# A change to a kernel

A Trainium2 kernel in raw Bass. Each change is traced through the code before it is run; then its result is given, and at the end why.

## The inputs

From the reference program:

~~~python
D_MODEL = 2048
BATCH = 1
SEQ = 256
DEPTH = 1
DEC_BATCH = 8
DEC_SEQ = 8
PAST_LEN = 256
PAGE_SIZE = 128
F32 = jnp.float32
N_META = 16
RMS_EPS = 1e-6
M_H = 4
M_DK = 128
M_DV = 256
M_CHUNK = 64
F_BIAS_INIT = 3.0
A_H = 8
A_DH = 128
IDX_H = 16
IDX_D = 64
TOPK_MAX = 256
Q_BLOCK = 128
REL_BUCKETS = 32
REL_MAX_DIST = 128
PEER_H = 8
PEER_DQ = 256
N_KEYS = 128
N_EXPERTS = N_KEYS * N_KEYS
PEER_TOPK = 16
PEER_BLOCK = 128
IN_SPLITS = (M_H * M_DK, M_H * M_DK, M_H * M_DV, M_H * M_DV, M_H, M_H,
             A_H * A_DH, A_H * A_DH, A_H * A_DH, IDX_H * IDX_D, IDX_D, IDX_H)
P_IN = sum(IN_SPLITS)
MIX = M_H * M_DV + A_H * A_DH
kernel_name = 'mlstm_dsa_peer_hybrid_step'
_drawn_inputs = setup_inputs
def setup_inputs(seed: int = 0) -> dict:
    key = jax.random.key(seed)
    ks = jax.random.split(key, 24)
    n_pages = PAST_LEN // PAGE_SIZE
    n_used = DEC_BATCH * n_pages
    n_pool = n_used + max(1, n_used // 4)
    def nrm(k, shape, s):
        return jax.random.normal(k, shape, F32) * s
    page_table = jax.random.permutation(ks[8], n_pool)[:n_used].reshape(DEC_BATCH, n_pages).astype(jnp.int32)
    return {
        'x_prompt': nrm(ks[0], (BATCH, SEQ, D_MODEL), 1.0),
        'x_sample': nrm(ks[1], (DEC_BATCH, DEC_SEQ, D_MODEL), 1.0),
        'cache_k': nrm(ks[2], (DEPTH, n_pool, PAGE_SIZE, A_H, A_DH), 1.0),
        'cache_v': nrm(ks[3], (DEPTH, n_pool, PAGE_SIZE, A_H, A_DH), 1.0),
        'cache_kidx': nrm(ks[4], (DEPTH, n_pool, PAGE_SIZE, IDX_D), 1.0),
        'state_C': nrm(ks[5], (DEPTH, DEC_BATCH, M_H, M_DK, M_DV), 0.1),
        'state_n': nrm(ks[6], (DEPTH, DEC_BATCH, M_H, M_DK), 0.1),
        'state_m': nrm(ks[7], (DEPTH, DEC_BATCH, M_H), 1.0),
        'page_table': page_table,
        'meta_tokens': nrm(ks[9], (N_META, D_MODEL), 1.0),
        'rel_bias': nrm(ks[10], (REL_BUCKETS, A_H), 0.5),
        'final_norm_g': 1.0 + nrm(ks[11], (D_MODEL,), 0.02),
        'norm1_g': 1.0 + nrm(ks[12], (DEPTH, D_MODEL), 0.02),
        'w_in': nrm(ks[13], (DEPTH, D_MODEL, P_IN), D_MODEL ** -0.5),
        'b_i': nrm(ks[14], (DEPTH, M_H), 0.1),
        'b_f': F_BIAS_INIT + nrm(ks[15], (DEPTH, M_H), 0.1),
        'mh_norm_g': 1.0 + nrm(ks[16], (DEPTH, M_H * M_DV), 0.02),
        'w_out': nrm(ks[17], (DEPTH, MIX, D_MODEL), MIX ** -0.5),
        'norm2_g': 1.0 + nrm(ks[18], (DEPTH, D_MODEL), 0.02),
        'peer_wq': nrm(ks[19], (DEPTH, D_MODEL, PEER_H * PEER_DQ), D_MODEL ** -0.5),
        'peer_k1': nrm(ks[20], (DEPTH, PEER_H, N_KEYS, PEER_DQ // 2), (PEER_DQ // 2) ** -0.5),
        'peer_k2': nrm(ks[21], (DEPTH, PEER_H, N_KEYS, PEER_DQ // 2), (PEER_DQ // 2) ** -0.5),
        'peer_u': nrm(ks[22], (DEPTH, N_EXPERTS, D_MODEL), D_MODEL ** -0.5),
        'peer_v': nrm(ks[23], (DEPTH, N_EXPERTS, D_MODEL), PEER_H ** -0.5),
    }
def setup_inputs(seed=0):
    import zlib
    import numpy as np
    out = dict(_drawn_inputs(seed))
    spreads = {}
    factors = {'final_norm_g': 8.423, 'b_f': 8.0, 'mh_norm_g': 3.107, 'norm2_g': 3.274}
    for name, (base, spread) in spreads.items():
        noise = np.random.default_rng([zlib.crc32(name.encode()), seed]).standard_normal(out[name].shape)
        drawn = base * np.exp(spread * noise) if base else spread * noise
        out[name] = __import__('jax').numpy.asarray(drawn.astype(out[name].dtype))
    for name, factor in factors.items():
        out[name] = (out[name] * factor).astype(out[name].dtype)
    return out
~~~

## The kernel

This version passes the check below. Parts that the changes do not touch are left out, as marked.

~~~python
from contextlib import ExitStack
import numpy as np
import concourse.bass as bass
from concourse import mybir
ALU = mybir.AluOpType
ACT = mybir.ActivationFunctionType
F32 = mybir.dt.float32
I32 = mybir.dt.int32
U32 = mybir.dt.uint32
FR = mybir.dt.float32r
AX_X = mybir.AxisListType.X
P = 128
D = 2048
KC = D // P
# ... lines 15 to 20 left out
AH, DH = 8, 128
IH, ID = 16, 64
TOPK_P = 64
PAST, PAGE = 256, 128
TOPK_S = (PAST + ST) // 4
KS = PAST + ST
QW = AH * ST // 2
QG = AH // 2 * (QW + ST)
HS = TS // 2
NK = 128
PH, PK = 8, 16
BUCKETS = 32
EPS = 1e-6
NEG = -1.0e30
GONE = -3.0e38
C_MQ, C_MK, C_MV, C_MO = 0, 512, 1024, 2048
C_IG, C_FG = 3072, 3076
C_AQ, C_AK, C_AV, C_IQ, C_IK, C_IW = 3080, 4104, 5128, 6152, 7176, 7240
J_MQ, J_MK, J_MV, J_MO, J_AQ, J_AK, J_AV, J_IQ = 0, 4, 8, 16, 24, 32, 40, 48
NJ = 56
TILES = NJ + 2
SLOTS = [*range(J_IQ, J_IQ + 8)]
for pair in range(2):
    SLOTS += [J_MQ + 2 * pair, J_MQ + 2 * pair + 1, J_MK + 2 * pair, J_MK + 2 * pair + 1, *range(J_MV + 4 * pair, J_MV + 4 * pair + 4)]
SLOTS += [*range(J_MO, J_MO + 8), *range(J_AQ, J_IQ)]
HEAD_FIRST = 18
IX_FIRST = 34
NO_META = {*range(J_MQ, J_MQ + 4), *range(J_MO, J_MO + 8), *range(J_AQ, J_AQ + 8), *range(J_IQ, J_IQ + 8)}
NAT = [(0, 128), (128, 128), (256, 16), (TP, TS)]
XTILES = [(0, 128), (128, 128), (256, 80)]
# ... lines 51 to 57 stand in the diff
SEEN = (META + P, TP)
SINCE = (0, 112, 240)
SCORE_AT = (0, 256, 400, 416)
SAMPLE_ORDER = (0, 4, 1, 5, 2, 6, 3, 7)
SAMPLE_BANK = {0: 0, 1: 0, 4: 1, 5: 1, 2: 2, 3: 2, 6: 3, 7: 3}
HD = 1024
HSTEPS = 6
SOONER = 6
POINTS_B = 2 * KC + 3 + 4 + 2 * KC + 1 + 8
LD = 256
SMALL_LOADS = 11
SM = 100
IROWS = MH + IH
def bucket_of(rel):
    rel = np.maximum(rel, 0)
    half = BUCKETS // 2
    nf = np.maximum(rel, 1).astype(np.float32)
    scale = np.float32(np.log(128 / half))
    large = half + (np.log(nf / np.float32(half)).astype(np.float32) / scale * np.float32(BUCKETS - half)).astype(np.int32)
    return np.where(rel < half, rel, np.minimum(large, BUCKETS - 1))
def head_row_at(h):
    return QW * (h // 2) + ST * (h % 2)
def constants():
    p = np.arange(P)
    out = {}
    out["ident"] = np.eye(P)
    out["ones"] = np.ones((P, P))
    out["iota"] = np.tile(np.arange(P), (P, 1))
    s = np.arange(TP)
    out["causal_p"] = np.stack([np.where(s[None] <= META + 128 * i + p[:, None], 0, NEG) for i in range(2)], 1).reshape(P, -1)
# ... lines 88 to 104 left out
    at, packed, col = {}, [], 0
    for name, a in out.items():
        at[name] = (col, a.shape)
# ... lines 108 to 110 left out
def plan_jobs():
# ... lines 112 to 114 left out
    early = [(key, n % 8) for n, key in enumerate(jobs)] + [(("gcols",), 4), (("bias", 0), 5), (("bias", 1), 6)] + [(("bt", h), 4 + h % 4) for h in range(AH)]
# ... lines 116 to 134 left out
    jobs = early + [(key, n % 8) for n, key in enumerate(jobs)]
# ... lines 136 to 142 left out
    jobs += [(("sO",), 6), (("sT2",), 5)]
# ... lines 144 to 147 left out
    jobs += [(("wq", 0, 0), 0), (("wq", 0, 1), 1), (("qt", 0, 0), 4), (("pS", 0, 0), 6), (("qt", 0, 1), 5), (("wq", 0, 2), 2), (("wq", 0, 3), 3),
             (("pS", 0, 1), 7), (("qt", 0, 2), 0), (("qt", 0, 3), 1), (("pS", 0, 2), 2), (("pS", 0, 3), 3)]
    jobs += pair_jobs("wo") + [(("xt", t, q), q) for t in (1, 2) for q in range(4)]
    jobs += pair_jobs("wq") + query_jobs(1) + query_jobs(2) + [(("gf", d), d) for d in range(4)]
    order, home, turn, used = {}, {}, {}, [0] * 8
    for n, (key, b) in enumerate(jobs):
        order[key], home[key], turn[key] = n, b, used[b]
        used[b] += 1
    return order, home, turn
def build(nc, a, o, consts, const_at):
# ... lines 158 to 160 left out
    def at(name, offset, shape, dt=F32):
        return nc.alloc_sbuf_tensor_at(name, shape, dt, offset=base + offset, align_bytes=4)
    def sem(name):
        return ctx.enter_context(nc.semaphore(name))
    UV_DR = a["peer_uv"]
    ROUNDS = [PH * PK, PH * PK, PH * PK // 2]
    FIRST = [0, PH * PK, 2 * PH * PK]
    TOTAL = sum(ROUNDS)
    COLS = [P, P, TS]
    def tile_of(r):
        t = 0 if r < FIRST[1] else 1 if r < FIRST[2] else 2
        return t, r - FIRST[t]
    APART = tuple(range(3, PH * PK - 4, 4))
    NEW = 124
    SLOT, USE = [], []
    for r in range(TOTAL):
        SLOT.append(r % NG if r < NEW else NG if r == NEW else SLOT[r - NG - 1])
        USE.append(SLOT[:r].count(SLOT[r]))
    def sums_by(r):
        return r + 1 - sum(1 for n in APART if n <= r)
    def row_used(eng, r):
        if r in APART:
            eng.wait_ge(S["apart_done"], APART.index(r) + 1)
        else:
            eng.wait_ge(S["acc_done"], sums_by(r))
    def rounds_by(point):
        return min(point, POINTS_B) * 3 // 2 + max(0, point - POINTS_B)
    def full_read(eng, n):
        part, k = n // KC, n % KC
        if k == KC - 1:
            take(eng, (("wo", "wq")[part], 0, 3))
        else:
            eng.wait_ge(S["wk_used"], (KC - 1) * part + k + 1)
    def raw_row(n):
# ... lines 195 to 200 stand in the diff
                n = KC * part + k
                if n >= NF:
                    full_read(sp, n - NF)
                sp.dma_start(raw_row(n)[:], w[P * k:P * k + P, :]).then_inc(wf_in[n % NF], 16)
        def weight_rows(w, part):
            for f, k in ((f, k) for f in range(2) for k in range(KC)):
# ... lines 207 to 222 stand in the diff
        full_rows(a["w_out"][0], 0, range(1))
        sp.wait_ge(S["knew_done"], SB)
        full_rows(a["w_out"][0], 0, range(1, 3))
        take(sp, ("sL", SB - 1))
        full_rows(a["w_out"][0], 0, range(3, 6))
        xp = a["x_prompt"][0]
        yp, ys = o["y_prompt"][0], o["y_sample"].rearrange("b t d -> (b t) d")
        take(sp, ("sP", SB - 1))
        full_rows(a["w_out"][0], 0, range(6, KC // 2))
        evacuated(sp, ("sT2",))
        sp.dma_start(h1[0][:], xp[0:P]).then_inc(S["xr_in"], 16)
        full_rows(a["w_out"][0], 0, range(KC // 2, KC))
        broadcast(g2, a["norm2_g"][0], "g2_in")
# ... lines 236 to 244 stand in the diff
        sp.dma_start(gf[0:1, :], row.rearrange("(a n) -> a n", a=1)).then_inc(S["gf_in"], 16)
        for t in range(2):
            sp.wait_ge(S["y_done"], t + 1)
            out(yp[P * t:P * t + P], h1[t][:])
        for d in range(4):
            part = slice(512 * d, 512 * d + 512)
            sp.wait_ge(S["y_done"], 3 + d)
            out(ys[:, part], h1[2][0:TS, part])
    def tail_tensor(pe, open_bank, close, flip):
        def add_rows(r):
            t, j = tile_of(r)
            w = COLS[t]
            if r in APART:
                return
            if j == 0:
                if t == 0:
                    banks_idle(pe, ("pS", 0, 3), range(4, 8))
                elif t == 1:
# ... lines 263 to 282 stand in the diff
            evacuated(pe, ("sO",))
            for c in range(AH // 2):
                mm = flip(b[:, c * P:(c + 1) * P], outS[:, c * DH:(c + 1) * DH], P)
            close(mm)
        def query(t, q, what):
            b = open_bank((what, t, q))
            evacuated(pe, (("wq" if what == "qt" else "qt"), t, q))
            for n in range(4):
                part = slice((4 * q + n) * P, (4 * q + n + 1) * P)
                if what == "qt":
                    mm = flip(b[:, n * P:(n + 1) * P], qqn[t][:, part], P)
                else:
                    mm = pe.matmul(b[:, n * P:(n + 1) * P], x2T[t][:, 4 * q + n, :], kT12[:, 4 * q + n, :], start=True, stop=True)
            close(mm)
        def first_query(k):
            if k == KC - 4:
                query(0, 0, "qt")
            elif k == KC - 3:
                pe.wait_ge(S["keys_in"], 16)
                query(0, 0, "pS")
            elif k == KC - 2:
                query(0, 1, "qt")
        def product(part, lhs, beside):
            key = ("wo", "wq")[part % 2]
            if part < 2:
                outs = [open_bank((key, 0, d)) for d in range(4)]
                if part == 0:
                    pe.wait_ge(S["lhs_lo"], 1)
                def cell(k, d):
                    n = KC * part + k
                    pe.wait_ge(S["wk_lo"], n + 1)
                    cols = slice(512 * d, 512 * d + 512)
                    pe.matmul(outs[d][:], lh[:, k, :], wfh[n % NH][:, cols], start=(k == 0), stop=False)
                    pe.matmul(outs[d][:], ll[:, k, :], wfh[n % NH][:, cols], start=False, stop=False)
                    mm = pe.matmul(outs[d][:], lh[:, k, :], wfl[n % NF][:, cols], start=False, stop=(k == KC - 1))
                    if k == KC - 1:
                        close(mm)
                    elif d == 3:
                        mm.then_inc(S["wk_used"], 1)
                for k in range(KC - 4):
                    if part and k % 4 == 0:
                        evacuated(pe, ("xt", 0, k // 4))
                    for d in range(4):
                        cell(k, d)
                    if k == 0 and part == 0:
                        sample_turn()
                if part:
                    evacuated(pe, ("xt", 0, 3))
                for d in range(2):
                    for k in range(KC - 4, KC - 1):
                        cell(k, d)
                for d in range(2):
                    cell(KC - 1, d)
                for k in range(KC - 4, KC):
                    for d in (2, 3):
                        cell(k, d)
                    if part and k < KC - 1:
                        beside(k)
                return
            for f in range(2):
                outs = [[open_bank((key, t, 2 * f + d)) for d in range(2)] for t in (1, 2)]
                for k in range(KC):
                    kept = part == 2 and k in HELD
                    if kept:
# ... lines 347 to 354 stand in the diff
                            if k == KC - 1:
                                close(mm)
                    if k < KC - 1 and not kept:
                        mm.then_inc(S["wk_used"], 1)
                    beside()
        def project(g, beside):
            tiles = ((0,), (1, 2))[g]
            if g:
                pe.wait_ge(S["mix_dup"], 1)
            product(2 * g, (mixB, mix2), beside)
            for _ in range(3):
                beside()
            for t in tiles:
                for q in range(4):
                    b = open_bank(("xt", t, q))
                    pe.wait_ge(S["x2n_done"], 4 * t + q + 1)
                    for n in range(4):
                        mm = flip(b[:, n * P:(n + 1) * P], x2n[t][:, (4 * q + n) * P:(4 * q + n + 1) * P], P)
                    close(mm)
                    if q % 2:
                        beside()
            if g == 0:
                product(1, (), first_query)
                for q, what in ((1, "pS"), (2, "qt"), (3, "qt"), (2, "pS"), (3, "pS")):
                    query(0, q, what)
                return
            evacuated(pe, ("xt", tiles[-1], 3))
            product(2 * g + 1, [x2T[t] for t in tiles], beside)
            beside()
            for t in tiles:
# ... lines 385 to 403 left out
    def weight_high(act, n):
        act.wait_ge(wf_in[n % NF], 16 * (n // NF + 1))
        if n >= NH:
            full_read(act, n - NH)
        nc.scalar.copy(wfh[n % NH][:], raw_row(n)[:]).then_inc(S["wk_hi"], 1)
    def weight_low(dve, n):
        dve.wait_ge(S["wk_hi"], n + 1)
        nc.vector.tensor_tensor(wfl[n % NF][:], raw_row(n)[:], wfh[n % NH][:].bitcast(F32), ALU.subtract).then_inc(S["wk_lo"], 1)
    def tail_scalar(act, link):
        def exp_gate(t, h):
            act.wait_ge(S["best_done"], PH * t + h + 1)
            nc.scalar.activation(gate[t][:, h, :], gate[t][:, h, :], ACT.Exp, accum_out=gsum[t][:, h:h + 1]).then_inc(S["gate_exp"], 1)
        def row_squares(t):
            w = COLS[t]
            row_used(act, FIRST[t] + ROUNDS[t] - 1)
            for d in range(4):
                ins = nc.scalar.activation(h1[t][0:w, 512 * d:512 * d + 512], accs[t][d][0:w, :], ACT.Square, accum_out=ssq[0:w, d:d + 1])
# ... lines 421 to 423 left out
            act.wait_ge(S["sums_ms"], t + 1)
            nc.scalar.activation(ssq[0:w, 0:1], ssq[0:w, 0:1], ACT.Sqrt).then_inc(S["sums_rms"], 1)
        def one_gelu(r):
            t, j = tile_of(r)
            act.wait_ge(S["dot_done"], r + 1)
            dot = dots[t % 2][:, j:j + 1]
            weight = gate[t][:].rearrange("p h k -> p (h k)") if t < 2 else gate2[:]
            nc.scalar.activation(dot, dot, ACT.Gelu).then_inc(S["gelu_done"], 1)
            if t < 2:
                act.wait_ge(S["gate_done"], PH * t + j // PK + 1)
            else:
                act.wait_ge(S["c_rows"], 1)
            act.wait_ge(S["gelu_done"], r + 1)
            nc.scalar.activation(dot, dot, ACT.Copy, scale=weight[:, j:j + 1]).then_inc(S["weight_done"], 1)
            if r not in APART:
                n = sums_by(r) - 1
                if n >= ND:
                    act.wait_ge(S["acc_done"], n - ND + 1)
                act.wait_ge(S["weight_done"], r + 1)
                src = ident if t < 2 else ident2[:]
                nc.scalar.activation(diag[n % ND][:, 0:COLS[t]], src, ACT.Copy, scale=dot).then_inc(S["diag_done"], 1)
            if t and j == 0:
                row_squares(t - 1)
            if t and j == 1:
                row_root(t - 1)
        def evacuate(key, dst):
            b = take(act, key)
            give(nc.scalar.copy(dst, b[:] if len(dst.shape) == 2 else b[:].rearrange("p (n w) -> p n w", n=4)), key)
        def project(g, beside):
            tiles = ((0,), (1, 2))[g]
            def squares_of(t, d):
                evacuated(act, ("wo", t, d))
                part = slice(512 * d, 512 * d + 512)
                return nc.scalar.activation(x2n[t][:, part], h1[t][:, part], ACT.Square, accum_out=nst[t][:, d:d + 1])
            if g == 0:
                for n in range(3, KC):
                    weight_high(act, n)
                nc.scalar.activation(nst[0][:, 6:7], ident[:, 0:1], ACT.Sqrt)
                for d in range(2):
                    squares_of(0, d)
                for n in range(KC, KC + 2):
                    weight_high(act, n)
                for d in range(2, 4):
                    ins = squares_of(0, d)
                ins.then_inc(S["norm_sq"], 1)
            else:
                for f in range(2):
                    for _ in range(KC):
                        beside()
                    take(act, ("wo", 2, 2 * f + 1))
                    for t in tiles:
                        for d in range(2):
                            ins = squares_of(t, 2 * f + d)
                ins.then_inc(S["norm_sq"], 1)
            beside()
            act.wait_ge(S["norm_ms"], g + 1)
            for t in tiles:
                ins = nc.scalar.activation(nst[t][:, 4:5], nst[t][:, 4:5], ACT.Sqrt)
            ins.then_inc(S["norm_rms"], 1)
            beside()
            beside()
            for t in tiles:
                for q in range(4):
                    if g:
                        evacuate(("xt", t, q), x2T[t][:, 4 * q:4 * q + 4, :])
                    else:
                        b = take(act, ("xt", 0, q))
# ... lines 491 to 493 left out
            if g == 0:
                for n in range(KC + 2, 2 * KC):
                    weight_high(act, n)
                for q, what in ((0, "wq"), (1, "wq"), (0, "qt"), (0, "pS"), (1, "qt"), (2, "wq"), (3, "wq"),
                                (1, "pS"), (2, "qt"), (3, "qt"), (2, "pS"), (3, "pS")):
                    if what == "wq":
# ... lines 500 to 503 left out
            else:
                for f in range(2):
# ... lines 506 to 509 left out
                    for t in tiles:
                        for d in range(2 * f, 2 * f + 2):
                            evacuate(("wq", t, d), qqn[t][:, 512 * d:512 * d + 512])
# ... lines 513 to 536 left out
        nc.scalar.activation(nst[0][:, 6:7], ident[:, 0:1], ACT.Sqrt)
        row_squares(2)
        row_root(2)
    def tail_pool(pool):
        take(pool, ("wq", 0, 3))
        for t in range(3):
# ... lines 543 to 545 left out
            for j in range(ROUNDS[t]):
# ... lines 547 to 549 left out
                if r == NEW:
                    take(pool, ("pS", 2, 3))
                    pool.wait_ge(S["x2n_done"], 12)
                elif r > NEW:
                    row_used(pool, r - NG - 1)
                elif r >= NG:
                    row_used(pool, r - NG)
                nc.gpsimd.indirect_dma_start(out=rows_in[SLOT[r]][:], out_offset=None, in_=UV_DR,
                                             in_offset=bass.IndirectOffsetOnAxis(ap=ids[:, j:j + 1], axis=0)).then_inc(row_in[SLOT[r]], 16)
    def tail_vector(dve, link):
# ... lines 560 to 572 left out
        def head_step(t, h, u):
# ... lines 574 to 578 left out
            elif u == 2:
# ... lines 580 to 582 left out
            elif u == 3:
# ... lines 584 to 588 left out
            elif u == 4:
# ... lines 590 to 605 left out
        def row_mean(t):
# ... lines 607 to 609 left out
            nc.vector.tensor_scalar(ssq[0:w, 0:1], yst[0:w, 0:1], 1.0 / D, EPS, ALU.mult, ALU.add).then_inc(S["sums_ms"], 1)
        def row_out(t):
# ... lines 612 to 616 left out
            for d in range(4):
                part = slice(512 * d, 512 * d + 512)
                ins = nc.vector.scalar_tensor_tensor(h1[t][0:w, part], accs[t][d][0:w, :], yst[0:w, 1:2], gf[0:w, part], ALU.mult, ALU.mult)
                if t == 2 or d == 3:
                    ins.then_inc(S["y_done"], 1)
        def one_dot(r):
            t, j = tile_of(r)
            dve.wait_ge(row_in[SLOT[r]], 16 * (USE[r] + 1))
            u = rows_in[SLOT[r]][:, 0:D]
            nc.vector.tensor_tensor_reduce(u, u, x2n[t][:], 1.0, 0.0, ALU.mult, ALU.add, dots[t % 2][:, j:j + 1]).then_inc(S["dot_done"], 1)
        def apart(r):
            n = APART.index(r)
            dve.wait_ge(S["weight_done"], r + 1)
            if n:
                dve.wait_ge(S["apart_done"], n)
            nc.vector.scalar_tensor_tensor(h1[0][:], rows_in[SLOT[r]][:, D:2 * D], dots[0][:, r:r + 1], h1[0][:], ALU.mult, ALU.add).then_inc(S["apart_done"], 1)
# ... lines 633 to 638 left out
        def project(g, beside):
            tiles = ((0,), (1, 2))[g]
            def add_input(t, d):
                part = slice(512 * d, 512 * d + 512)
                b = take(dve, ("wo", t, d))
                give(nc.vector.tensor_tensor(h1[t][:, part], h1[t][:, part], b[:], ALU.add), ("wo", t, d))
# ... lines 645 to 649 left out
            dve.wait_ge(S["xr_in"], 48 if g else 16)
# ... lines 651 to 665 left out
            for t in tiles:
                link(nc.vector.tensor_reduce(nst[t][:, 5:6], nst[t][:, 0:4], AX_X, ALU.add))
                ins = nc.vector.tensor_scalar(nst[t][:, 4:5], nst[t][:, 5:6], 1.0 / D, EPS, ALU.mult, ALU.add)
# ... lines 669 to 672 left out
            for t in tiles:
                link(nc.vector.reciprocal(nst[t][:, 5:6], nst[t][:, 4:5]))
                for q in range(4):
                    part = slice(512 * q, 512 * q + 512)
                    nc.vector.scalar_tensor_tensor(x2n[t][:, part], h1[t][:, part], nst[t][:, 5:6], g2[:, part], ALU.mult, ALU.mult).then_inc(S["x2n_done"], 1)
                if t == 1:
                    beside()
            if g == 0:
                for q in range(4):
                    b = take(dve, ("xt", 0, q))
                    dve.wait_ge(S["lhs_hi"], q + 2)
                    give(nc.vector.tensor_tensor(ll[:, 4 * q:4 * q + 4, :], b[:].rearrange("p (n w) -> p n w", n=4),
# ... lines 685 to 691 left out
        def samples_twice():
            evacuated(dve, ("sT2",))
            link(nc.vector.tensor_tensor(ident2[:], ident[:, 0:TS], ident[:, TS:P], ALU.add))
# ... lines 695 to 698 left out
        dve.wait_ge(S["x2n_done"], 4)
# ... lines 700 to 703 left out
        def beside():
            point[0] += 1
            last = min(rounds_by(point[0]), TOTAL)
# ... lines 707 to 709 left out
            while done[0] < last or step:
                r, done[0] = done[0], min(done[0] + 1, last)
                if r < last:
                    one_dot(r)
                    if r - 1 in APART:
                        apart(r - 1)
                if done[0] == last:
# ... lines 717 to 719 left out
                if r < last:
# ... lines 721 to 729 left out
    with ctx:
        NC0 = 3 * P
        c0 = at("c0", 0, [P, NC0])
        ident, ones, iota = c0[:, 0:P], c0[:, P:2 * P], c0[:, 2 * P:3 * P]
# ... lines 734 to 739 left out
        xnat = at("xnat", PR, [P, 3, D])
# ... lines 741 to 747 left out
        g1 = at("g1", 8192, [P, D])
        squares = at("squares", 16384, [P, D])
        grow = at("grow", 6016, [56, P])
        xnh = at("xnh", NR + 512, [P, KC, T], FR)
        xnl = at("xnl", WR + 33024, [P, KC, T], FR)
        wh = [at(f"wh{s}", NR + 22016 + 8192 * s, [P, KC, P], FR) for s in range(2)]
        wl = [at(f"wl{s}", WR + s * 16384, [P, KC, LD], FR) for s in range(2)]
# ... lines 755 to 805 left out
        cout = at("cout", HK + 8224, [P, DV])
        kwz = at("kwz", HK + 9248, [TS, SB, DK])
        qz = at("qz", HK + 13344, [P, SB, TS // 2 + ST])
        hnorm = [at(f"hnorm{s}", HK + 14624 + 1024 * s, [P, DV]) for s in range(2)]
        hnormS = at("hnormS", HK + 16672, [TS, DV])
        AV = PR + J_AV * CH
        relu = [at(f"relu{s}", AV + 6400 + s * 1088, [P, TP]) for s in range(3)]
        TS0 = NR + 33088
        natk = [at(f"natk{s}", WR + s * 2048, [P, 512]) for s in range(8)]
        nki = at("nki", WR + 20992, [P, 4, ID])
        bt = at("bt", 8192, [P, AH, BTW])
        logit = [at(f"logit{s}", PR + 1088 * s, [P, TP]) for s in range(3)]
        probT = [at(f"probT{s}", PR + 3264 + s * 1536, [P, 3, P]) for s in range(2)]
        iqz = at("iqz", WR + 24640, [P, SB, P])
        kiT = at("kiT", PR + 22976, [P, SB, KS])
        reluS = at("reluS", WR, [P, SB, KS])
        wz = at("wz", TS0, [P, SB * (TS + ST)])
        kT = [at(f"kT{s}", o_, [P, AH, KS]) for s, o_ in enumerate((NR, 113408, PR + 14528))]
        pz = at("pz", 96768, [P, 2, AH, 2 * HS - ST])
        vpage = [at(f"vpage{s}", o_, [P, 2, AH * DH]) for s, o_ in enumerate((PR + 6336, NR + 8448, PR + 22976, PR + 14528))]
        values_at = lambda b: vpage[3 if b == SB - 1 else b % 3]
        pzn = at("pzn", NR + 38400, [TS, AH, TS])
        newS = at("newS", NR + 40448, [P, TS])
        same8 = at("same8", NR + 40704, [TS, SB])
        qpad = at("qpad", 100352, [P, NQ, 2 * QG])
        scoreS = at("scoreS", 134752, [TS, KS])
        keepS = at("keepS", TS0 + 2304, [TS, KS])
        biasS = at("biasS", 133696, [P, KS])
        top8S = at("top8S", TS0 + 3360, [P, 8])
        logitS = [at(f"logitS{s}", AV + 2304 + s * 1056, [P, KS]) for s in range(2)]
# ... lines 836 to 851 stand in the diff
        best = at("best", TK + 128, [P, 2, PK])
        besti = at("besti", TK + 256, [P, 2, PK], U32)
        bestf = at("bestf", TK + 384, [P, 2, PK])
        place = at("place", TK + 512, [P, 2, PK], U32)
        placef = at("placef", TK + 640, [P, 2, PK])
        slot = at("slot", TK + 768, [P, 2, PK])
        cand = at("cand", TK + 896, [P, PK * PK])
        equal = at("equal", TK + 1920, [P, PK, PK])
        gsum = [at(f"gsum{n}", TK + 2944 + 32 * n, [P, PH]) for n in range(3)]
        ssq = at("ssq", TK + 3040, [P, 4])
        yst = at("yst", TK + 3056, [P, 4])
        nst = [at(f"nst{n}", TK + 3072 + 32 * n, [P, 8]) for n in range(3)]
        ident2 = at("ident2", TK + 3168, [P, TS])
        gf = at("gf", WR + 33024, [P, D])
        mix2 = at("mix2", 128512, [P, KC, P])
        x2n = [at(f"x2n{n}", 154368 + 8192 * n, [P, D]) for n in range(3)]
        x2T = [at(f"x2T{n}", o_, [P, KC, P]) for n, o_ in enumerate((178944, WR + 33024 + 8192, 128512))]
        qqn = [at(f"qqn{n}", o_, [P, D]) for n, o_ in enumerate((187136, 178944, 187136))]
        sc = [at(f"sc{n}", o_, [P, 2 * PH, NK]) for n, o_ in enumerate((187136, 178944, 187136))]
        kT12 = at("kT12", 195328, [P, 2 * PH, NK])
        g2 = at("g2", 203520, [P, D])
        expert = [at(f"expert{n}", 2048 + 512 * n, [P, PH * PK], I32) for n in range(3)]
        gate = [at(f"gate{n}", 3584 + 512 * n, [P, PH, PK]) for n in range(3)]
        dots = [at(f"dots{n}", 5120 + 512 * n, [P, PH * PK]) for n in range(2)]
        expert2 = at("expert2", small, [P, PH * PK // 2], I32)
        gate2 = at("gate2", small + 256, [P, PH * PK // 2])
        bank = [ctx.enter_context(nc.psum_tensor(f"bank{i}", [P, 512], F32)) for i in range(8)]
        accs = [bank[4:8], bank[0:4], bank[4:8]]
        rb_dram = nc.dram_tensor("rb_dram", (AH, RW), F32).ap()
        bank_free = [sem(f"bank_free{i}") for i in range(8)]
        mm_ready = sem("mm_ready")
        S = {n: sem(n) for n in (
            "const_in", "ki_sent", "v_sent", "m_sent", "small_in", "x_in0", "x_in1", "x_in2", "g1_in", "mean_done", "rms_done",
            "gate_rows", "bhot_in", "bt_in", "act_step", "vec_step", "square", "square_used",
            "rnorm_sqrt", "rnorm_done", "xn_done", "xnh_done", "xnl_done", "w_hi", "w_lo", "w_in0", "w_in1",
            "proj_mm", "proj_lo", "proj_hi", "gates", "gates_ln", "rows_done", "rows_exp",
            "decay_done", "decay_raw", "exp_step", "den", "var", "mk_copied", "mix_done", "ssq", "rms", "cout_sent", "c_in", "c_sent",
            "head_zero", "kwz_done", "natk_sent0", "natk_sent1", "out_sent", "row_sent", "relu_used", "logit_done",
            "exp_done", "prob_done", "iqz_zero", "iqz_done", "ki_in", "iqz_half", "sO_done", "pz_zero", "knew_done", "wz_done", "keepS_done",
            "qpad_zero", "qpad_done", "k_in0", "k_in1", "k_in2", "v_in0", "v_in1", "v_in2", "v_in_last", "logitS_done", "expS_done", "probS_done",
            "best_done", "gate_exp", "e_done", "wk_used", "wk_hi", "wk_lo", "lhs_hi", "lhs_lo", "xr_in", "g2_in", "keys_in", "norm_sq", "norm_ms", "norm_rms",
            "x2n_done", "mix_dup", "c_rows",
# ... lines 894 to 900 stand in the diff
            return bank[HOME[key]]
        def give(ins, key):
            return ins.then_inc(bank_free[HOME[key]], 1)
        def evacuated(eng, key):
            eng.wait_ge(bank_free[HOME[key]], TURN[key] + 1)
        def banks_idle(eng, key, which=range(8)):
            for b in which:
                n = sum(1 for k in JOB if HOME[k] == b and JOB[k] <= JOB[key])
                if n > 0:
                    eng.wait_ge(bank_free[b], n)
        def tile_width(n):
            return SM if n == 1 else P
        def tile_tokens(n):
            return META if n >= 2 and SLOTS[n - 2] in NO_META else 0
        def evacuated_by(n):
            return ("proj_lo", 2 * (n // 4) + n % 4) if n % 4 < 2 else ("proj_hi", 2 * (n // 4) + n % 4 - 1)
        scale_k = float(DK) ** -0.5
        scale_a = float(DH) ** -0.5
        scale_i = float(ID) ** -0.5 * float(IH) ** -0.5
        block = ctx.enter_context(nc.Block())
        outs_sent = [0]
        @block.sync
        def _(sp):
            def out(dst, src):
                outs_sent[0] += 1
                sp.dma_start(dst, src).then_inc(S["out_sent"], 16)
            def load_block(b):
                if b >= 2:
                    sp.wait_ge(S["proj_mm"], 2 * b - 3)
                if b == 0:
# ... lines 931 to 937 left out
            xp, xs, mt = a["x_prompt"][0], a["x_sample"].rearrange("b t d -> (b t) d"), a["meta_tokens"]
            sp.dma_start(xnat[0:META, 0, :], mt).then_inc(S["x_in0"], 16)
            sp.dma_start(xnat[META:P, 0, :], xp[0:P - META]).then_inc(S["x_in0"], 16)
            g = a["norm1_g"][0]
            sp.dma_start(g1[:], bass.AP(tensor=g.tensor, offset=g.offset, ap=[[0, P], [1, D]])).then_inc(S["g1_in"], 16)
            sp.dma_start(xnat[:, 1, :], xp[P - META:2 * P - META]).then_inc(S["x_in1"], 16)
            sp.dma_start(xnat[0:META, 2, :], xp[2 * P - META:SEQ]).then_inc(S["x_in2"], 16)
# ... lines 945 to 973 left out
            for b in range(5, TILES // 2):
# ... lines 975 to 986 left out
                elif part == 1 and 0 <= h < MH:
# ... lines 988 to 1014 left out
            for i, (_, w_) in enumerate(NAT):
                sp.dma_start(rows_out("kidx", i), nki[0:w_, i, :]).then_inc(S["ki_sent"], 16)
            for i, (_, w_) in enumerate(NAT):
# ... lines 1018 to 1055 left out
        def _(pe):
# ... lines 1057 to 1062 left out
            def flip(out_, in_, rows):
                return pe.transpose(out_, in_, ident[0:rows, 0:rows])
# ... lines 1065 to 1085 left out
            def head_rows(h):
# ... lines 1087 to 1098 left out
                for f in range(2):
                    b = open_bank(("nV", h, f))
                    for j, (c, w) in enumerate(NAT):
                        mm = flip(b[0:w, j * P:(j + 1) * P], projT[:, J_MV + 2 * h + f, c:c + w], P)
                    close(mm)
            def head_sums(h):
                b = open_bank(("nK", h))
                for j, (c, w) in enumerate(NAT):
# ... lines 1107 to 1122 left out
                for q in range(SB // 2):
                    for n in range(2):
                        at_ = n * SB // 2 * (TS // 2 + ST) + q * TS // 2
                        pe.matmul(halves_[n], wide[:, at_:at_ + TS // 2], C0[:, n * SB // 2 + q, :], start=(q == 0), stop=False, skip_group_check=True)
                for n in range(2):
                    mm = pe.matmul(halves_[n], gatedS[:, TS // 2 * n:TS // 2 * n + TS // 2], mv_nat[0:TS, 3, :], start=False, stop=True, skip_group_check=True)
                close(mm)
            def head_states(h):
                pe.wait_ge(S["kwz_done"], h + 1)
                for n, q in enumerate(SAMPLE_ORDER):
# ... lines 1133 to 1158 left out
            for i, (_, w) in enumerate(XTILES):
# ... lines 1160 to 1168 left out
            for n in range(1, TILES):
# ... lines 1170 to 1173 left out
                if n == HEAD_FIRST - 2:
# ... lines 1175 to 1177 left out
                    for j, (c, w) in enumerate(NAT):
                        mm = flip(b[0:w, MH * j:MH * j + MH], crow[:, c:c + w], MH)
                    for j, (c, w) in enumerate(NTILES):
# ... lines 1181 to 1207 left out
            for i, (c, w) in enumerate(NAT):
                mm = flip(b[0:w, ID * i:ID * i + ID], ikT[0:ID, c:c + w], ID)
            close(mm)
            for i, (c, w) in enumerate(NAT):
# ... lines 1212 to 1260 left out
            heads_out = open_bank(("sO",))
# ... lines 1262 to 1264 left out
            def sample_logits(q):
# ... lines 1266 to 1269 left out
                for e in range(2):
                    for g in range(AH // 2):
                        cell = 2 * (QW + ST) * g + QW * e
                        pe.matmul(b[QW * g:QW * g + QW, 0:KS], qpad[:, q % NQ, cell:cell + QW], kT[q % 3][:, 2 * g + e, :],
                                  start=(e == 0), stop=False, skip_group_check=True)
            def sample_mask(q):
                b = bank[HOME["sL", q]]
                pick = const("pick_b")[:, q * QW:q * QW + QW]
                for g in range(AH // 2):
                    mm = pe.matmul(b[QW * g:QW * g + QW, 0:KS], pick, keepS[:], start=False, stop=True, skip_group_check=True)
# ... lines 1280 to 1283 left out
            for q in range(SB + 2):
# ... lines 1285 to 1288 left out
                if q >= 2:
# ... lines 1290 to 1296 left out
                    for four in range(AH // 4):
                        for g in range(2):
                            for h in range(4 * four, 4 * four + 4):
                                mm = pe.matmul(head_tokens(h, half), pz[:, g, h, since:since + HS], values_at(n)[:, g, h * DH:(h + 1) * DH],
                                               start=(n == 0 and g == 0 and four == 0), stop=False, skip_group_check=True)
# ... lines 1302 to 1312 left out
            for half in range(2):
                for h in range(AH):
                    mm = pe.matmul(head_tokens(h, half), pzn[:, h, HS * half:HS * half + HS], av_nat[0:TS, 3, h * DH:(h + 1) * DH],
                                   start=False, stop=True, skip_group_check=True)
# ... lines 1317 to 1319 left out
        def _(act):
# ... lines 1321 to 1325 left out
            def row_square(i):
                w = XTILES[i][1]
                act.wait_ge(S[f"x_in{i}"], (32, 16, 32)[i])
                nc.scalar.activation(squares[0:w, :], xnat[0:w, i, :], ACT.Square, accum_out=rms1[0:w, i:i + 1]).then_inc(S["square"], 1)
# ... lines 1330 to 1374 left out
            def head_squares(h):
                b = take(act, ("nK", h))
                nc.scalar.mul(mk_nat[:], b[0:TS, 3 * P:4 * P], scale_k).then_inc(S["mk_copied"], 1)
                for i in range(2):
                    b = take(act, ("mN", h, i))
                    nc.scalar.activation(hst[:, i:i + 1], b[:, DV:DV + 1], ACT.Abs).then_inc(S["den"], 1)
                    nc.scalar.activation(hnorm[i][:], b[:, 0:DV], ACT.Square, accum_out=hst[:, 3 + i:4 + i]).then_inc(S["ssq"], 1)
                b = take(act, ("sN", h))
                nc.scalar.activation(hst[0:TS, 2:3], b[0:TS, DV:DV + 1], ACT.Abs).then_inc(S["den"], 1)
                nc.scalar.activation(hnormS[:], b[0:TS, 0:DV], ACT.Square, accum_out=hst[0:TS, 5:6]).then_inc(S["ssq"], 1)
# ... lines 1385 to 1393 left out
            nc.scalar.activation(rms1[:, 5:6], ident[:, 0:1], ACT.Sqrt)
# ... lines 1395 to 1400 left out
            for n in range(1, TILES + 2):
# ... lines 1402 to 1412 left out
                elif n == 9:
# ... lines 1414 to 1416 left out
                elif HEAD_FIRST < n <= HEAD_FIRST + 4 * MH and (n - HEAD_FIRST) % 4 == 1:
# ... lines 1418 to 1420 left out
                elif HEAD_FIRST < n <= HEAD_FIRST + 4 * MH and (n - HEAD_FIRST) % 4 == 2:
                    head_squares((n - HEAD_FIRST - 2) // 4)
                elif n == 38:
# ... lines 1424 to 1427 left out
            for i, (_, w) in enumerate(NAT):
                ins = nc.scalar.copy(nki[0:w, i, :], b[0:w, ID * i:ID * i + ID])
            give(ins, ("natki",))
            for i, (_, w) in enumerate(NAT):
# ... lines 1432 to 1434 left out
            for i in range(2):
                for h in range(AH + 3):
                    if h < AH:
                        k = i * AH + h
                        act.wait_ge(S["logit_done"], k + 1)
                        nc.scalar.activation(logit[k % 3][:, 0:SEEN[i]], logit[k % 3][:, 0:SEEN[i]], ACT.Exp, bias=st[:, k % 2:k % 2 + 1], scale=-1.0,
                                             accum_out=st[:, 2 + k % 2:3 + k % 2]).then_inc(S["exp_done"], 1)
# ... lines 1442 to 1459 left out
            for q in range(SB + 1):
                if q < SB:
                    act.wait_ge(S["logitS_done"], q + 1)
                    nc.scalar.activation(logitS[q % 2][:], logitS[q % 2][:], ACT.Exp, bias=stS[:, q % 2:q % 2 + 1],
                                         accum_out=stS[:, 2 + q % 2:3 + q % 2]).then_inc(S["expS_done"], 1)
# ... lines 1465 to 1473 left out
            b = take(act, ("sO",))
            give(nc.scalar.copy(outS[:], b[:]), ("sO",))
# ... lines 1476 to 1526 left out
        def _(dve):
# ... lines 1528 to 1532 left out
            def row_scale(i):
# ... lines 1534 to 1536 left out
                nc.vector.tensor_scalar(r, r, 1.0 / D, EPS, ALU.mult, ALU.add).then_inc(S["mean_done"], 1)
# ... lines 1538 to 1630 left out
            def head_states(h):
                for g, pair in enumerate(((0, 1), (4, 5), (2, 3), (6, 7))):
# ... lines 1633 to 1655 left out
            for n in range(1, TILES + 2):
# ... lines 1657 to 1666 left out
                elif n == 3:
                    gate_inputs()
                elif n == 5:
# ... lines 1670 to 1673 left out
                elif n == 6:
                    scans([(TP + ST * q, ST, m0[:, q:q + 1]) for q in range(SB)])
                elif n == 7:
                    gate_rows()
                elif 10 < n <= 10 + AH // 2:
# ... lines 1679 to 1681 left out
                elif 48 <= n < 56:
# ... lines 1683 to 1686 left out
                elif n == HEAD_FIRST - 1:
# ... lines 1688 to 1690 left out
                    for j, (_, w) in enumerate(NAT):
                        nc.vector.tensor_copy(ccol[0:w, j, :], b[0:w, MH * j:MH * j + MH])
                    for j, (_, w) in enumerate(NTILES):
# ... lines 1694 to 1700 left out
                elif HEAD_FIRST < n <= HEAD_FIRST + 4 * MH:
# ... lines 1702 to 1716 left out
            for i, (_, w) in enumerate(NAT):
# ... lines 1718 to 1765 left out
            link(nc.vector.tensor_reduce(same8[:], ident[0:TS, 0:TS].rearrange("p (b t) -> p b t", t=ST), AX_X, ALU.add))
            for q in range(SB + 1):
                if q == 2:
                    dve.wait_ge(S["lhs_hi"], 1)
                    nc.vector.tensor_tensor(ll[:], mixA[:], lh[:].bitcast(F32), ALU.subtract).then_inc(S["lhs_lo"], 1)
# ... lines 1771 to 1795 left out
OUTS = [("y_prompt", (1, SEQ, D)), ("y_sample", (SB, ST, D)),
# ... lines 1797 to 1800 left out
def kernel(**inputs):
# ... lines 1802 to 1814 left out
    small = np.zeros((D, SM), w.dtype)
# ... lines 1816 to 1823 left out
    rows = arrays["in_x_sample"].reshape(TS, D)
    arrays["in_x_twice"] = np.concatenate([rows, rows], 0)
    a["x_twice"] = nc.dram_tensor("in_x_twice", (2 * TS, D), F32, kind="ExternalInput").ap()
# ... lines 1827 to 1840 left out
~~~

## The check

Each version is built for the chip and then run in the instruction-level simulator with its race detector on. The run must end, and the outputs must be finite and agree with the reference within bounds. A version can fail by a data race, a semaphore race, a deadlock, NaN or inf, wrong values, a read of memory that it has not written, or a refusal by the build. The simulator fills memory that was never written with NaN and refuses most reads of bytes that still belong to an earlier tile.

## Change 1, to the kernel above

~~~diff
--- before.py
+++ after.py
@@ -51,7 +51,7 @@
 NTILES = [(0, 128), (128, 128), (256, 64)]
 BTW = 400
 RW = 528
-NG, ND, NW, NF, NH = 4, 4, 6, 7, 4
+NG, ND, NW, NF, NH = 5, 4, 4, 7, 4
 NQ = 3
 HELD = (KC - 2, KC - 1)
 RING = KC - len(HELD)
@@ -195,6 +195,17 @@
         return held[HELD.index(n)] if n in HELD else wf[n % NF]
     def ring_row(part, f, k):
         return RING * f + k if part == 2 else 2 * RING + KC * f + k
+    def half_home(r):
+        n = r - 2 * RING
+        return (r % NW, r // NW) if n < 0 else ((2, 3, 4, 5)[n % NW], n // NW + (RING // 2 if n % NW < 2 else 0))
+    def half_read(eng, r):
+        n = r - 2 * RING
+        if n < 0:
+            eng.wait_ge(S["wk_used"], 2 * (KC - 1) + r + 1)
+        elif n % KC == KC - 1:
+            take(eng, ("wq", 2, 2 * (n // KC) + 1))
+        else:
+            eng.wait_ge(S["wk_used"], 2 * (KC - 1) + 2 * RING + n - n // KC + 1)
     def tail_sync(sp, out):
         def full_rows(w, part, rows_=range(KC)):
             for k in rows_:
@@ -207,16 +218,21 @@
                 if part == 2 and k in HELD:
                     continue
                 r = ring_row(part, f, k)
-                last = r - NW - 2 * RING
-                if r < NW:
-                    full_read(sp, 2 * KC - 1)
-                elif last < 0:
-                    sp.wait_ge(S["wk_used"], 2 * (KC - 1) + r - NW + 1)
-                elif last % KC == KC - 1:
-                    take(sp, ("wq", 2, 2 * (last // KC) + 1))
+                n = r - 2 * RING
+                if r < 2:
+                    take(sp, ("sO",))
+                elif r < NW:
+                    full_read(sp, 2 * KC - 6)
+                elif n in (2, 3):
+                    sp.wait_ge(S["x2n_done"], 12)
                 else:
-                    sp.wait_ge(S["wk_used"], 2 * (KC - 1) + 2 * RING + last - last // KC + 1)
-                sp.dma_start(wk[r % NW][:], w[P * k:P * k + P, HD * f:HD * f + HD]).then_inc(wk_in[r % NW], 16)
+                    half_read(sp, r - 2 if n in (0, 1) else r - NW)
+                s = half_home(r)[0]
+                sp.dma_start(wk[s][:], w[P * k:P * k + P, HD * f:HD * f + HD]).then_inc(wk_in[s], 16)
+                if r == NW - 1:
+                    take(sp, ("wq", 0, 3))
+                    sp.dma_start(h1[1][:], xp[P:2 * P]).then_inc(S["xr_in"], 16)
+                    sp.dma_start(h1[2][:], a["x_twice"]).then_inc(S["xr_in"], 16)
         def broadcast(dst, src, done):
             sp.dma_start(dst[:], bass.AP(tensor=src.tensor, offset=src.offset, ap=[[0, P], [1, D]])).then_inc(S[done], 16)
         sp.wait_ge(S["qpad_done"], SB)
@@ -236,9 +252,6 @@
         full_rows(a["peer_wq"][0], 1, range(KC // 2))
         sp.dma_start(kT12[:], a["keys"].rearrange("d (n k) -> d n k", n=2 * PH)).then_inc(S["keys_in"], 16)
         full_rows(a["peer_wq"][0], 1, range(KC // 2, KC))
-        take(sp, ("wq", 0, 3))
-        sp.dma_start(h1[1][:], xp[P:2 * P]).then_inc(S["xr_in"], 16)
-        sp.dma_start(h1[2][:], a["x_twice"]).then_inc(S["xr_in"], 16)
         weight_rows(a["w_out"][0], 2)
         weight_rows(a["peer_wq"][0], 3)
         row = a["final_norm_g"]
@@ -263,20 +276,19 @@
                     banks_idle(pe, ("gf", 3), range(4))
                 elif t == 2:
                     pe.wait_ge(S["y_done"], 1)
+            if t and j == 0:
+                for d in range(4):
+                    pe.matmul(accs[t][d][0:w, :], ident[:, 0:w], h1[t][:, 512 * d:512 * d + 512], start=True, stop=False, skip_group_check=True)
             pe.wait_ge(S["diag_done"], sums_by(r))
             pe.wait_ge(row_in[SLOT[r]], 16 * (USE[r] + 1))
             last = j == ROUNDS[t] - 1
-            if t == 0:
-                residual = {ROUNDS[0] - 3: (0,), ROUNDS[0] - 2: (1,), ROUNDS[0] - 1: (2, 3)}.get(j, ())
-                if residual:
-                    pe.wait_ge(S["apart_done"], len(APART))
-            else:
-                residual = (j - 1,) if 1 <= j <= 4 else ()
-            for d in residual:
-                pe.matmul(accs[t][d][0:w, :], ident[:, 0:w], h1[t][:, 512 * d:512 * d + 512], start=False, stop=False, skip_group_check=True)
+            if t == 0 and last:
+                pe.wait_ge(S["apart_done"], len(APART))
+                for d in range(4):
+                    pe.matmul(accs[t][d][0:w, :], ident[:, 0:w], h1[t][:, 512 * d:512 * d + 512], start=False, stop=False, skip_group_check=True)
             for d in range(4):
                 mm = pe.matmul(accs[t][d][0:w, :], diag[(sums_by(r) - 1) % ND][:, 0:w], rows_in[SLOT[r]][:, D + 512 * d:D + 512 * d + 512],
-                               start=(j == 0), stop=last, skip_group_check=True)
+                               start=(r == 0), stop=last, skip_group_check=True)
             mm.then_inc(S["acc_done"], 1)
         def sample_turn():
             b = open_bank(("sT2",))
@@ -347,8 +359,9 @@
                         weights = [held[HELD.index(k)][:, HD * f + 512 * d:HD * f + 512 * d + 512] for d in range(2)]
                     else:
                         r = ring_row(part, f, k)
-                        pe.wait_ge(wk_in[r % NW], 16 * (r // NW + 1))
-                        weights = [wk[r % NW][:, 512 * d:512 * d + 512] for d in range(2)]
+                        s, turn = half_home(r)
+                        pe.wait_ge(wk_in[s], 16 * (turn + 1))
+                        weights = [wk[s][:, 512 * d:512 * d + 512] for d in range(2)]
                     for n in range(2):
                         for d in range(2):
                             mm = pe.matmul(outs[n][d][:], lhs[n][:, k, :], weights[d], start=(k == 0), stop=(k == KC - 1))
@@ -836,16 +849,17 @@
         stS = at("stS", AV + 4416, [P, 4])
         outS = at("outS", 8192, [P, AH * DH // 2])
         h1 = [at(f"h1_{n}", 8192 + 8192 * n, [P, D]) for n in range(3)]
-        rows_in = [at(f"rows_in{n}", o_, [P, 2 * D]) for n, o_ in enumerate((32768, 49152, 65536, 81920, 195328))]
+        rows_in = [at(f"rows_in{n}", o_, [P, 2 * D]) for n, o_ in enumerate((32768, 49152, 65536, 81920, 100352, 195328))]
         diag = [at(f"diag{n}", 98304 + 512 * n, [P, P]) for n in range(ND)]
-        wk = [at(f"wk{n}", 100352 + 4096 * n, [P, HD]) for n in range(NW)]
+        half_at = (170752, 174848, 116736, 120832, 203520, 207616)
+        wk = [at(f"wk{n}", o_, [P, HD]) for n, o_ in enumerate(half_at)]
         full_at = (88064, 62464, 70656, 100352, 108544, 116736, 78848)
         wf = [at(f"wf{n}", o_, [P, D]) for n, o_ in enumerate(full_at)]
         wfl = [at(f"wfl{n}", o_, [P, D], FR) for n, o_ in enumerate(full_at)]
         wfh = [at(f"wfh{n}", o_, [P, D], FR) for n, o_ in enumerate((29696, 54272, 46080, 37888))]
         held = [at(f"held{n}", o_, [P, D]) for n, o_ in enumerate((WR + 33024, 162560))]
         lh = at("lh", 16640, [P, KC, P], FR)
-        ll = at("ll", 176384, [P, KC, P], FR)
+        ll = at("ll", 178944, [P, KC, P], FR)
         TK = 124928
         sums = at("sums", TK, [P, PK])
         pair = at("pair", TK + 64, [P, PK], U32)
@@ -894,7 +908,7 @@
             "dot_done", "gelu_done", "gate_done", "weight_done", "diag_done", "acc_done", "apart_done", "sums_sq", "sums_ms", "sums_rms", "y_done", "gf_in",
         )}
         row_in = [sem(f"row_in{n}") for n in range(NG + 1)]
-        wk_in = [sem(f"wk_in{n}") for n in range(NW)]
+        wk_in = [sem(f"wk_in{n}") for n in range(6)]
         wf_in = [sem(f"wf_in{n}") for n in range(NF)]
         def take(eng, key):
             eng.wait_ge(mm_ready, JOB[key] + 1)
~~~

### Trace

1. The hunks in order.
 - Constants: NG 4→5 (gather slots), NW 6→4 (half-row ring).
 - `half_home(r)` and `half_read(eng, r)` are new: slot and turn, and the wait for a half row's last read.
 - `weight_rows`: new waits, slot `s`, semaphore `wk_in[s]`; the h1[1]/h1[2] loads move in after r == NW-1.
 - `tail_sync`: the old place of those loads is removed.
 - `add_rows`: for t>0 the residual opens the banks at j==0 with start=True; for t==0 all four residuals sit in the last round; `start=(r == 0)`.
 - `product`: weights come from `half_home`.
 - Addresses: rows_in gains 100352; wk has six addresses; ll moves 176384→178944.
 - `wk_in`: six semaphores.

2. `half_home` counts. KC=16, RING=14, so part 2 has r=0..27 and part 3 has r=28..59. For r<28: slot r%4, turn r//4, seven uses each (turns 0..6). For n=0..31: slots (2,3,4,5)[n%4], turn n//4 + (RING//2=7 if n%4<2). Slots 2,3 continue at turn 7; slots 4,5 start at 0. The PE wait 16*(turn+1) matches each slot's DMA sequence. No two loads of one slot are in flight together, provided the reload waits for the read.

3. Reload waits. r=0,1: `take(sp, ("sO",))`. r=2,3: `full_read(sp, 26)`: part 1, k=10, wk_used ≥ 15+11=26. r=4..27: half_read(r-4): wk_used ≥ 30+r-3. Part 2 increments only for k<KC-1 and not kept: k=0..13, 14 per f, 28 in all, so r's read is increment 30+r+1. n=0,1 (slots 2,3): half_read(r-2), r=28→26, r=29→27; slots 26%4=2, 27%4=3. Good. n=2,3 (slots 4,5): x2n_done≥12. n≥4: half_read(r-4), n-4 in the same slot. In part 3, increments for k<15: 15 per f, n - n//16 + 1 over 58. Correct; the last row uses take of ("wq",2,2f+1).

4. Bytes of the slots. Each wk is HD*4=4096 bytes. Slots 0,1: 170752..178944. Slots 2,3: 116736..124928. Slots 4,5: 203520..211712, which is g2 (203520+8192). TK=124928 begins at the end of slot 3.

5. Slots 0,1: who held 170752..178944? x2n[2] is 154368+16384=170752 to 178944. x2n[2] is written after part 2 (project g=1), so slots 0,1 must be read for the last time before. Their last rows are r=24,25, which part 2 reads. Does the DVE x2n[2] write follow? It needs norm_rms, which follows squares after ("wo",2,3), closed at the end of part 2. Closed. held[1] is 162560..170752 = x2n[1]; adjacent, not overlapping. ll previously 176384..184576 overlapped slot 1; now 178944..187136, disjoint.

6. When slots 0,1 load: after sO is ready. Issue in program order puts this after full_rows part 1 anyway, which ended with n=31; raw_row(31) waits full_read(24), so PE has long passed. What else lies there in the early phase? The early arrays with PR/NR/WR bases are unseen, but likely all are from attention or before; sO and sT2 precede part 1. full_rows n=31 requires wk_used≥25. All attention accesses before part 0 on PE; DVE/ACT users of that region would precede the mixing. x2n[0] at 154368..162560 is untouched.

7. ll at 178944: x2T[0] is also 178944..187136, and qqn[1], sc[1]. Is ll live with x2T[0]? In part 1, the PE reads ll as `ll[:, k, :]` against wfh while `query(0,*,"pS")` reads x2T[0][:, 4q+n, :]. In project g=0, DVE writes ll from xt: `give(tensor_tensor(ll[:, 4q:4q+4], b..., ` with the ACT side reading xt into something in omitted lines 491-493. With ll = x2n minus lh, if x2T[0] is a separate full copy, it would be written to the same bytes as ll.

8. Test that. The ACT `if g: evacuate(("xt",t,q), x2T...) else: b = take(act, ("xt",0,q))` then lines left out; `lhs_hi` waits q+2 in DVE, so ACT writes lh there. pS for t=0 reads x2T[0], so someone fills it: probably ACT copy or DVE in lines 685-691. In the before version ll was 176384..184576 and x2T[0] 178944..187136, an overlap of 5632 bytes already, with ll k≥5 over x2T[0] blocks 0..10. Thus the passing code would have broken in the same way if x2T[0] were written before part 1 read ll. So each block of x2T[0] must be formed after part 1's reads of the ll rows on its own bytes.

9. How can x2T[0] be formed with ll overlapping? query(0,0,"pS") is called by first_query at KC-3 of part 1, before all of part 1's k rows finish: after cells k=13 for d 2,3. Cells k=14,15 still read ll rows 14,15. In the old layout, pS q=0 needs x2T[0] blocks 0..3 = 178944..180992, old ll rows (178944-176384)/512=5..8. At that point ll rows 5..8 have been read for all d. So a writer (ACT or DVE, left out) fills x2T[0] blocks after a wait. In the new layout ll row k sits exactly on x2T[0] block k. Blocks 0..3 on ll rows 0..3; their last reads are earlier than rows 5..8, since k=0..11 run in order for all d. Blocks 4q..4q+3: old ll rows 4q+5..4q+8; new rows 4q..4q+3, always read earlier. Old block 11..15 covered no ll; new blocks 11..15 cover ll rows 11..15. Blocks 12..15 (q=3) now conflict with rows 12..15, read last at part 1's end; before they conflicted with none.

10. Block 11 belongs to q=2, old range rows 13..15 for blocks 8..10, so q=2's write already needed ll's last read (row 15). Does q=3's write come after q=2's? If x2T[0] is formed as lh+ll, the sum also reads ll of rows 12..15 at the same bytes (in place, element by element). If by q order on one engine after q=2's wait, it closes. With the old shifted layout, an lh+ll sum for block j would overwrite ll row j+5 before that row is summed, for ascending order. So the old form probably was a second evacuation or a copy of x2n flips elsewhere; the writer is in lines left out. If the xt evacuation wrote x2T[0] while ll is written, old code would clash with ll too: it passed, so it does not.

11. Another writer of ll's new bytes: part 0 writes ll in `nc.vector.tensor_tensor(ll[:], mixA...)` at q==2 of the sample loop, waiting only lhs_hi≥1. New extra range 184576..187136 versus attention-era tensors live at q=2 (vpage, kT, qpad, at unseen PR/NR bases): the bases are left out. The freed bytes 176384..178944 are the reason for the move. kT/vpage symbolic but for kT[1] at 113408: PR+22976+8192; NR and WR unknown. wk slots 0,1 needing `sO` cover 170752..178944, consistent with sample tensors there. No sum can be formed.

12. Slots 2,3: 116736..124928 = full_at[5], the row n%7==5: n=5,12,19,26. Last is n=26, whose read is full_read(26). Matches `2*KC-6`=26 exactly. wfl[5] shares it; the PE read of wfl for n=26, k=10 increments wk_used 26 with d==3, after d=0..2. n=27 to 31 are slots 6,0,1,2,3. Closed. mix2 at 128512 and best/cand at TK≥124928 are not overlapped.

13. Slots 4,5 over g2: x2n_done≥12 means the last x2n (t=2,q=3) has read g2. gather slot 195328..211712 (rows_in[5]) covers kT12, g2 and slots 4,5; it is used at r==NEW after ("pS",2,3). Good. rows_in[4] is 100352..116736: full_at[3],[4] held n≡3,4 mod 7: n=24,25 and 31 (31%7=3). The pool first takes ("wq",0,3), closed at part 1's end, so n=31's wfl has been read. diag at 98304..100352 is below. qpad and others are earlier. rows_in[4] ends at 116736 where slot 2 begins.

14. SLOT/USE: r<124: r%5; r==124: 5; later SLOT[r-6]. Six-cycle; r=125 reuses SLOT[119]=4; r-NG-1=119. row_used fits. r>=5 uses row_used(r-5). Sound.

15. h1 loads moved: after r==3's DMA, take ("wq",0,3). h1[1],h1[2] span 16384..32768: lh is 16640..24832, wfh[0] 29696..37888, both last read at part 1. But pS for t=0 comes via x2T, not lh. If x2T[0] is built from lh+ll later, the h1 load could clash; the old wait was the same. Weight loads r=0..3 now precede it: r=2,3 need n=26 read by PE, which needs full rows already issued. No cycle: PE part 1 does not need xr_in 48.

16. add_rows. t=1, j==0: banks_idle passes, h1[1] opens with start=True. APART begins at 3 and is t=0 only, so j==0 is always reached. h1[1] was complete before x2n; row_squares(0) writes h1[0], not h1[1]. t=2 opens banks 4..7 after y_done≥1, and the w=64 group clears both quadrants; later matmuls accumulate across the same columns. row_squares(1) writes h1[1] after row_used of round 255, so after the opening reads. For t=2, `ident[:,0:w]` picks 64 rows. t=0: start at r==0; last j=127 has the residual with stop=False, then stop. APART range(3,124,4) excludes 127, and apart_done for r=123 needs weight_done only. DVE apart of 123 runs when dot 124 runs; no cycle. For later t, `start=(r==0)` is False. The residual-first change is only a rounding change.

17. Deadlock check with five slots: gather r=5 needs round 0 accumulated, which waits banks_idle on ("pS",0,3), as before. Bank release for slot 124: ("pS",2,3) independent of late rounds except points; more slots relax it.

18. Weighing. Waits, turns and bytes of the new rings close. The riskiest access is the first write into `wk` slots 0,1 over 170752..178944, closed by the `sO` take and by program order behind the part 1 rows; next is `ll` lying on `x2T[0]`, where the printed lines show an overlap of the same kind before, and rows move to earlier reads except 11..15, whose writer is left out. The forecast is a pass.

Verdict before the run: it passes the check (chance of passing: 72 in 100).

### Result

The version failed with a data race.

~~~text
RaceCondition: Single-core race (core 0)
WRITE(x2n2_224) without proper synchronization with prior op WRITE(wk0_173) that updates wk_in0 to 80, but this WRITE only waited on wk_in0 >= 64. The prior op is SDMA packets on HWDGE queue of SP (qSPDynamicHW) engines 0,1,2,3,4,5,6,7,8,9,10,11,12,13,14,15 (#191 on engine 0).
Prior Instruction I-852 :  SP DMACopy wait:S[wk_used]>=43 out=[dt.float32@wk0_173_set:[[1024, 128], [1, 1024]]] in=[dt.float32@in_w_out_set+525312:[[2048, 128], [1, 1024]]] queue=qSPDynamicHW mode=Copy oob_is_err=True cce_op=AluOpType.bypass single_packet=False ant_dge_precooked=True  update:S[wk_in0]+=16
Current Instruction I-8772 : ACT Activation wait:S[bank_free2]>=19 out=[dt.float32@x2n2_224_set:[[2048, 128], [1, 512]], dt.float32@nst2_218_set:[[8, 128], [1, 1]]] in=[dt.float32@h1_2_162_set:[[2048, 128], [1, 512]], 0, 1, 0] func=ActivationFunctionType.Square 
~~~

## Trying a fix

The prior op loads `wk[0]`. Its `wk_used>=43` is `half_read` of r=12, so it is r=16: slot 0, turn 4, bringing `wk_in0` to 80, and offset 525312 = 2048*256+1024 gives k=2, f=1. The ACT Square, waiting on `bank_free2>=19`, is `squares_of(2, d)`, whose dump is `x2n[2]`. After f=0 and `take(act, ("wo", 2, 1))`, ACT writes columns 0..1023, bytes 170752..174848, exactly `wk[0]`; its ordering covers only `wk_in0` 64. The first two entries of `half_at` set this off. Step 5 counted only squares after `("wo",2,3)`. Tile 2's squares must wait for all of part 2. Tile 1's stay: their dump covers only the f=0 half of `held[1]`. Moving `wk[0]` would need other free bytes.

~~~diff
--- before.py
+++ after.py
@@ -486,6 +486,6 @@
                     take(act, ("wo", 2, 2 * f + 1))
                     for t in tiles:
-                        for d in range(2):
-                            ins = squares_of(t, 2 * f + d)
+                        for d in range(2 * f, 2 * f + 2) if t == 1 else range(4 * f):
+                            ins = squares_of(t, d)
                 ins.then_inc(S["norm_sq"], 1)
             beside()
~~~

All four tile 2 squares now follow `("wo",2,3)`, after every PE read, and thus every load, of slots 0 and 1. Part 3 uses slots 2 to 5 only. `norm_sq` still rides on `squares_of(2, 3)`, and the sums keep their columns of `nst[2]`. The later `bank_free` waits stay satisfiable, since any further increments follow those counted. The remaining risk is a hidden fault around `g2`, the gather slots or the residual openings; their printed waits appear closed. Chance of passing: 84 in 100.

The patched version passed the check.

The run confirms that moving tile 2's first two squares behind `("wo",2,3)` cures the race, though the patched version was not run on a chip. It gives up their overlap with half f=1. "Tile 2's squares must wait for all of part 2" is false: only the dump collides, so finished columns 0 to 1023 of `x2n[1]` could take it, with any wait ACT needs against its own earlier write there (not run).

## Why change 1 failed

An output kept only for its `accum_out` is still a write and needs the ordering of one. That follows from the printed `squares_of`, whose dump is `x2n[t]`. Before the change `wk` ended at 124928, so no refill of the ring could meet a dump in `x2n[2]`. Slot 1 stays safe: it lies on columns 1024 to 2047 of `x2n[2]`, which are written only after `("wo", 2, 3)`, when r=25 has been read. So of the two entries of `half_at` that the fix blamed, only the first sets the race off.

A chip can be harmed too: by the message, nothing orders the ACT write after the SP load, and the Trainium skill's overview says engines run in parallel unless semaphores order them. Squares landing between load and PE read would be multiplied as weights (not run).

The trace in hindsight. Step 5 went wrong. It asked only about the DVE write, "It needs norm_rms, which follows squares after ("wo",2,3)", and closed there. It mentioned the squares without looking at where they go or at the loop `for f in range(2)` around them: x2n[2] is first written after the first half, while slot 0 still serves r=16, 20 and 24. Step 18 then named the right bytes but closed only the first load, not the reloads.

Step 6 also miscounts: `full_read(24)` waits for 15 + 9 = 24, not 25. Step 11 lists `qpad` among tensors at unseen bases, though its offset, 100352, is printed. Step 16 says that the apart round r=123 needs `weight_done` only; `apart` also waits for `apart_done` to reach 30, a count the DVE itself has raised before, so no cycle follows. Steps 7 to 10 speculate on `ll` and `x2T[0]` without settling it; the patched version keeps that placement and passes.

To carry over. When a ring buffer is moved onto a later tensor's bytes, list every write to that tensor, including throwaway outputs beside an `accum_out`, and check each against every refill and every read of the ring, not only the first.
